# A change to a kernel

A Trainium2 kernel in raw Bass. Each change is traced through the code before it is run; then its result is given, and at the end why.

## The inputs

From the reference program:

~~~python
D_MODEL = 1024
BATCH = 1
SEQ = 512
DEPTH = 2
GRID_W = 64
CTX_LEN = 256
HEAD_DIM = 64
ATTN_HEADS = 8
KV_HEADS = 2
Q_PER_KV = ATTN_HEADS // KV_HEADS
ATTN_WIDTH = ATTN_HEADS * HEAD_DIM
KV_WIDTH = KV_HEADS * HEAD_DIM
WINDOW = 128
BLOCK = 128
FOURIER_GROUPS = 4
FOURIER_GROUP_DIM = 64
FOURIER_WIDTH = FOURIER_GROUPS * FOURIER_GROUP_DIM
CONV_GROUPS = 4
CONV_WIDTH = 256
CONV_TAPS = 3
MIX_WIDTH = ATTN_WIDTH + FOURIER_WIDTH + CONV_WIDTH
PROJ_SIZES = (ATTN_WIDTH, KV_WIDTH, KV_WIDTH, ATTN_WIDTH,
              FOURIER_WIDTH, FOURIER_WIDTH,
              CONV_WIDTH, CONV_WIDTH, CONV_WIDTH, CONV_WIDTH)
PROJ_WIDTH = 2 * ATTN_WIDTH + 2 * KV_WIDTH + 2 * FOURIER_WIDTH + 4 * CONV_WIDTH
ROPE_FREQS = HEAD_DIM // 4
ROPE_BASE = 10000.0
NORM_EPS = 1e-6
A_HEADS = 6
A_PAIRS = ((128, 1), (512, 4), (2048, 16))
B_HEADS = 4
B_QK_DIM = 32
B_V_DIM = 2 * B_QK_DIM
C_HEADS = 6
C_Q_LORA = 256
C_KV_LORA = 128
C_NOPE = 64
C_ROPE = 32
C_V = 64
ROPE_THETA = 10000.0
def setup_inputs(seed=0):
    out = dict(first_inputs(seed))
    for name, value in second_inputs(seed + 1).items():
        if name != "x":
            out[name + "_2"] = value
    return out
def setup_inputs(seed=0):
    import zlib
    import numpy as np
    out = dict(_drawn_inputs(seed))
    spreads = {}
    factors = {'b_mod': 2.918,
     'sink': 8.0,
     'conv_b': 8.0,
     'q_norm_g_2': 8.0,
     'kv_norm_g_2': 8.0,
     'diff_lambda_2': 7.142,
     'subln_g_2': 6.466}
    for name, (base, spread) in spreads.items():
        noise = np.random.default_rng([zlib.crc32(name.encode()), seed]).standard_normal(out[name].shape)
        drawn = base * np.exp(spread * noise) if base else spread * noise
        out[name] = __import__('jax').numpy.asarray(drawn.astype(out[name].dtype))
    for name, factor in factors.items():
        out[name] = (out[name] * factor).astype(out[name].dtype)
    return out
~~~

## The kernel

This version passes the check below. Parts that the changes do not touch are left out, as marked.

~~~python
from contextlib import ExitStack
import numpy as np
import concourse.bass as bass
from concourse import mybir
F32 = mybir.dt.float32
F32R = mybir.dt.float32r
ALU = mybir.AluOpType
ACT = mybir.ActivationFunctionType
AX_X = mybir.AxisListType.X
P = 128
D = 1024
KD = D // P
SEQ, CTX, DEPTH = 512, 256, 2
XT, CT = SEQ // P, CTX // P
TOK = SEQ + CTX
NT = XT + CT
# ... lines 17 to 33 left out
class Signal:
    def __init__(self, nc, ctx, seen, name):
        self.sem = ctx.enter_context(nc.semaphore(name))
        self.seen = seen.setdefault(name, {})
        self.count = 0
    def nth(self, key, by=1):
        self.count += by
        self.seen[key] = self.count
        return by
    def name_latest(self, key):
        self.seen[key] = self.count
    def at(self, key):
        return self.seen.get(key, 1)
    def after(self, key):
        return self.sem, self.at(key)
# ... lines 49 to 103 left out
def _program(nc, I, out, seen):
    ctx = ExitStack()
    with ctx:
        base = -(-nc.sbuf_base // 64) * 64
        names = {}
        def at(name, shape, off, dt=F32):
            n = 4 * int(np.prod(shape[1:]))
            assert base + off + n <= nc.sbuf_usable_end, (name, off, n)
            names[name] = (off, n)
            return nc.alloc_sbuf_tensor_at(name, shape, dt, offset=base + off)
# ... lines 114 to 122 left out
        ident = put("ident", [P, P])
# ... lines 124 to 129 left out
        mod = put("mod", [P, 2, 24])
        mod_a = put("mod_a", [P, 2, KD])
# ... lines 132 to 141 left out
        res = put("res", [P, XT, D])
        res_c_at = off
        res_c = put("res_c", [P, CT, D])
        ph = off
        h_hi = put("h_hi", [P, KD, TOK], F32R)
        h_lo = put("h_lo", [P, KD, TOK], F32R)
        mix_at = off
        q1 = put("q1", [P, 4, TOK])
        k1 = put("k1", [P, TOK])
        ga = put("ga", [P, 4, TOK])
        gf = put("gf", [P, 2, TOK])
        cz = put("cz", [P, 2, TOK])
        cb = put("cb", [P, 2, TOK])
        v1 = put("v1", [P, NT, P])
        uf_at = off
# ... lines 157 to 166 left out
        mod_row = put("mod_row", [4, 2, 256])
# ... lines 168 to 173 stand in the diff
        four = at("four", [P, 2, 2, TOK], names["h_hi"][0] + 4 * 4 * TOK)
        conv_y = at("conv_y", [P, 2, TOK], names["h_lo"][0] + 4 * 4 * TOK)
        sc = at("sc", [P, 4, 5 * P + 8], names["h_hi"][0])
        pt = at("pt", [P, 2, 5 * P], names["h_lo"][0])
        k_twice = at("k_twice", [P, KVH, TOK], names["h_lo"][0] + 4 * 2 * 5 * P, F32R)
        k_lo = [at(f"k_lo{g}", [P, TOK], names[where][0], F32R) for g, where in enumerate(("cos1", "k1"))]
        assert names["sin1"][0] == names["cos1"][0] + names["cos1"][1] and 4 * TOK <= names["cos1"][1] + names["sin1"][1]
# ... lines 181 to 184 left out
        y1 = at("y1", [P, NT, D], mix_at)
# ... lines 186 to 233 left out
        ps = ctx.enter_context(nc.psum_tensor("ps", [P, 8, 512], F32))
# ... lines 235 to 257 left out
        s_hi = Signal(nc, ctx, seen, "hi")
        s_hi_c = Signal(nc, ctx, seen, "hi_c")
# ... lines 260 to 271 left out
        s_lo = Signal(nc, ctx, seen, "lo")
        s_lo_c = Signal(nc, ctx, seen, "lo_c")
        s_mixed = Signal(nc, ctx, seen, "mixed")
        s_mm = Signal(nc, ctx, seen, "mm")
        s_mod = Signal(nc, ctx, seen, "mod")
        s_mod_c = Signal(nc, ctx, seen, "mod_c")
        s_mod_out = Signal(nc, ctx, seen, "mod_out")
        s_mod_row = Signal(nc, ctx, seen, "mod_row")
        s_mod_x = Signal(nc, ctx, seen, "mod_x")
        s_normed = Signal(nc, ctx, seen, "normed")
        s_nt = Signal(nc, ctx, seen, "nt")
# ... lines 283 to 286 left out
        s_proj = Signal(nc, ctx, seen, "proj")
# ... lines 288 to 300 left out
        s_scores = Signal(nc, ctx, seen, "scores")
        s_cond_in = Signal(nc, ctx, seen, "cond_in")
        s_mod_in = Signal(nc, ctx, seen, "mod_in")
        s_ctx_turned = Signal(nc, ctx, seen, "ctx_turned")
        s_side = Signal(nc, ctx, seen, "side")
        s_silu = Signal(nc, ctx, seen, "silu")
        s_ssq = Signal(nc, ctx, seen, "ssq")
        s_stored = Signal(nc, ctx, seen, "stored")
# ... lines 309 to 327 left out
        s_x_final = Signal(nc, ctx, seen, "x_final")
        s_x_landed = [Signal(nc, ctx, seen, f"x_landed{i}") for i in range(3)]
        s_xn = Signal(nc, ctx, seen, "xn")
        s_xt = Signal(nc, ctx, seen, "xt")
        s_y = Signal(nc, ctx, seen, "y")
        s_y_gated = Signal(nc, ctx, seen, "y_gated")
# ... lines 334 to 444 left out
        VB = []
# ... lines 446 to 456 left out
        def units1(l):
            u = []
            for h in range(HEADS):
                b = HD * (h // 4)
                for i in range(XT + (CT if l < DEPTH - 1 else 0)):
# ... lines 462 to 468 left out
                    both, g = q_parts[:, h % 2, P * i:P * i + P], h // 4
# ... lines 470 to 541 left out
        for step in range(STEPS):
# ... lines 543 to 555 left out
        def _(sp):
            for n, (what, loads, _) in enumerate(stream):
# ... lines 558 to 586 left out
                if n in (2, 3):
                    t = 2 * (n - 2)
                    sp.dma_start(res[:, t:t + 2, :], I["x"][0, t * P:(t + 2) * P, :].rearrange("(t p) d -> p t d", p=P)).then_inc(s_x_landed[n - 2].sem, 16)
                if n == 4:
                    sp.dma_start(res_c[:], I["ctx"][0].rearrange("(t p) d -> p t d", p=P)).then_inc(s_x_landed[2].sem, 16)
            for t in range(XT):
                sp.wait_ge(s_x_final.sem, s_x_final.at((2 * DEPTH - 1, t)))
                sp.dma_start(out[0, P * t:P * t + P, :], res[:, t, :]).then_inc(s_stored.sem, 16)
            sp.wait_ge(s_stored.sem, 16 * XT)
        @block.gpsimd
        def _(pool):
            pool.memset(ones[:], 1.0).then_inc(s_ones.sem, s_ones.nth(0))
            pool.memset(wf[:], 0.0).then_inc(s_wf_zero.sem, s_wf_zero.nth(0))
            def tile_lo_part(i, p):
# ... lines 601 to 605 left out
                                   ALU.subtract).then_inc(s_tile_lo.sem, s_tile_lo.nth((what, p)))
                s_tile_lo.name_latest(what)
            def ctx_lo(l, k):
                pool.wait_ge(s_hi_c.sem, s_hi_c.at((l, k)))
                pool.tensor_tensor(h_lo[:, k, SEQ:], tmp_x[:, k, :], h_hi[:, k, SEQ:].bitcast(F32),
                                   ALU.subtract).then_inc(s_lo_c.sem, s_lo_c.nth((l, k)))
            for m in range(3):
                for k in (2 * m, 2 * m + 1):
                    ctx_lo(0, k)
# ... lines 615 to 618 left out
            ctx_lo(0, 7)
# ... lines 620 to 631 stand in the diff
                    R = slice(HD, QC)
                    pool.wait_ge(s_kr_parts.sem, s_kr_parts.at(what[0]))
                    pool.wait_ge(s_tile_lo.sem, s_tile_lo.at(splits[i - 1]))
                    pool.tensor_tensor(kc[R, 0, :], qr[R, 1, :], tmp_c[R, 1, :], ALU.add).then_inc(s_kr_all.sem, s_kr_all.nth((what[0], 0)))
# ... lines 636 to 642 left out
        def _(act):
            todo = list(splits)
            def split_next(halves=(0, 1)):
                if not todo:
                    return
                what = todo[0]
                i = split_at[what]
                for n in halves:
                    if n == 0:
                        if i >= SPLIT:
                            act.wait_ge(s_mm.sem, s_mm.at(("tile", splits[i - SPLIT])))
                        wait_landed(act, what)
                    a, b = HALF * n, min(HALF * n + HALF, width(what))
                    if a < b:
                        act.activation(w_hi[:, i % SPLIT, a:b], raw_of(what)[:, a:b], ACT.Copy).then_inc(s_tile_hi.sem, s_tile_hi.nth((what, n)))
                    if n == 1:
                        s_tile_hi.name_latest(what)
                        todo.pop(0)
            def root(key, a, n):
                act.wait_ge(s_var.sem, s_var.at(key))
                act.activation(rstd[:, a:a + n], ssq[:, a:a + n], ACT.Sqrt).then_inc(s_root.sem, s_root.nth(key))
            def squares(l, t):
                src = res[:, t, :] if t < XT else res_c[:, t - XT, :]
                act.activation(xn[:, t, :], src, ACT.Square, accum_out=ssq[:, 8 + t:9 + t]).then_inc(s_ssq.sem, s_ssq.nth((l, "pre", t)))
# ... lines 667 to 701 left out
            for dst, src in cond_vectors:
                act.dma_start(dst, src).then_inc(s_cond_in.sem, 16)
            for dst, src in vectors[0:4]:
                act.dma_start(dst, src).then_inc(s_vectors.sem, 16)
# ... lines 706 to 708 left out
            act.activation(cond_hl[:, :, 0:2], cond[:], ACT.Copy).then_inc(s_cond_hi.sem, s_cond_hi.nth(0))
            def first_row(i):
                act.wait_ge(s_mm.sem, s_mm.at(("tile", FIRST[i])))
                if i >= 2:
                    act.wait_ge(s_mod.sem, s_mod.at(FIRST[i - 2]))
                act.activation(mod_row[0:2, i % 2, :], ps[0:2, ROW_BANK[i], 0:256], ACT.Copy).then_inc(s_mod_row.sem, s_mod_row.nth(FIRST[i]))
            def ctx_hi(l, k):
                act.wait_ge(s_mod_c.sem, s_mod_c.at((l, k)))
                act.activation(h_hi[:, k, SEQ:], tmp_x[:, k, :], ACT.Copy).then_inc(s_hi_c.sem, s_hi_c.nth((l, k)))
            def first_rows(m):
# ... lines 719 to 732 stand in the diff
            squares(0, 0)
            squares(0, 1)
            first_row(2)
            act.wait_ge(s_x_landed[1].sem, 16)
            squares(0, 2)
            first_row(3)
            root((0, "pre", "x"), 8, XT)
            act.wait_ge(s_x_landed[2].sem, 16)
            squares(0, 4)
            root((0, "pre", "ctx"), 8 + XT, CT)
# ... lines 743 to 791 stand in the diff
                for g in range(nt // 2):
                    act.wait_ge(s_mm.sem, s_mm.at((l, ("uf",), g, 0)))
                    act.activation(uf_hi[:, 2 * g:2 * g + 2, :].rearrange("p t c -> p (t c)"),
                                         ps[:, (6, 7, 5)[g], :], ACT.Copy).then_inc(s_uf_hi.sem, s_uf_hi.nth((l, g)))
                split_next()
                for part, n in ((0, XT), (1, CT)):
                    act.wait_ge(s_v_turned.sem, s_v_turned.at((l, part)))
                    act.activation(v1[:, XT * part:XT * part + n, :].rearrange("p t c -> p (t c)"),
                                   ps[:, 6 + part, 0:n * P], ACT.Copy).then_inc(s_v_out.sem, s_v_out.nth((l, part)))
# ... lines 801 to 833 left out
                                             ACT.Copy).then_inc(s_four_out.sem, s_four_out.nth((l, i, "ctx")))
# ... lines 835 to 860 left out
                for t in range(nt):
                    act.wait_ge(s_gated.sem, s_gated.at((l, t)))
                    act.activation(h_hi[:, 0:4, P * t:P * t + P],
                                         tmp_m[:, t % 2, :].rearrange("p (c n) -> p c n", c=4), ACT.Copy).then_inc(s_hi.sem, s_hi.nth((l, "m", t)))
                act.wait_ge(s_lo.sem, s_lo.at((l, "m", nt - 1)))
                split_next()
                for t in range(nt):
                    act.wait_ge(s_mm.sem, s_mm.at((l, "out", 0, t)))
                    act.activation(y1[:, t, 0:512], ps[:, t, :], ACT.Copy).then_inc(s_y.sem, s_y.nth((l, 0, t)))
                for s in range(parts):
                    for b in range(2):
                        act.wait_ge(s_gate_mm.sem, s_gate_mm.at((l, s, b)))
# ... lines 873 to 901 stand in the diff
                        root((l, "post", t), t, 1)
                    split_next()
                    evict(2)
                    root((l, "post", 2), 2, 1)
# ... lines 906 to 910 left out
            for l in range(DEPTH):
# ... lines 912 to 926 left out
                for what, dst, scale in (("bq", bq, -32 ** -0.5), ("bk", bk, 1.0)):
                    for c in range(2):
# ... lines 929 to 931 left out
                        for m in range(4):
                            for other in (0, 2 if what == "bq" else 1):
                                to = 32 * ((m + other) % 4)
                                act.activation(dst[to:to + 32, 4 * c + m, :], ps[32 * m:32 * m + 32, BB[what][c], :], ACT.Copy,
                                               scale=scale).then_inc(s_b_hi.sem, s_b_hi.nth((y, what, c, m, other > 0)))
# ... lines 937 to 1055 left out
        def _(pe):
            emptied = {b: s_ones.after(0) for b in range(8)}
            def begin(what):
                i = split_at[what] % SPLIT
                return w_hi[:, i, :], w_lo[:, i, :]
# ... lines 1061 to 1066 left out
            def left(what):
                s_mm.name_latest(("tile", what))
            def mm3(o, lhs, rhs, first, last):
                pe.matmul(o, lhs[1], rhs[0], start=first, stop=False)
                pe.matmul(o, lhs[0], rhs[1], start=False, stop=False)
# ... lines 1072 to 1084 stand in the diff
                for g in range(2):
                    b = bank_of(y, what, t) + g
                    pe.wait_ge(*emptied[b])
                    emptied[b] = s_lo.after((y, what, t, g))
                    for c in range(4):
                        m = pe.transpose(ps[:, b, P * c:P * c + P], res[:, t, P * (4 * g + c):P * (4 * g + c) + P], ident[:])
                    m.then_inc(turned.sem, turned.nth((y, t, g)))
            def paired():
                return [(0, 0), (1, 0), (0, 1), (1, 1), (2, 0), (3, 0), (2, 1), (3, 1)]
            def mod(what):
# ... lines 1095 to 1165 left out
            pe.transpose(ps[:, 7, 0:16], vec[0:16, :], ident[0:16, 0:16]).then_inc(s_vec_mm.sem, s_vec_mm.nth(0))
# ... lines 1167 to 1169 left out
            def first_mod(i):
# ... lines 1171 to 1177 left out
                left(what)
            def first_turn(i):
                pe.wait_ge(s_mod_row.sem, s_mod_row.at(FIRST[i]))
# ... lines 1181 to 1222 stand in the diff
            pe.wait_ge(s_vectors.sem, 16 * len(vectors))
            pe.transpose(ps[:, 2, 0:NV], vec[0:NV, :], ident[0:NV, 0:NV]).then_inc(s_vec_mm.sem, s_vec_mm.nth(1))
# ... lines 1225 to 1229 left out
            first_turn(2)
# ... lines 1231 to 1274 stand in the diff
                    if (k, part) in lo_seen:
                        return
                    lo_seen.add((k, part))
                    if part == 0:
# ... lines 1279 to 1288 stand in the diff
                        for k in range(KD):
                            need((l, *what), 256 * (k + 1))
                            rows_ready(k, part)
                            m = mm3(ps[:, b, 0:n], both_parts(w, lambda r: r[:, k, P * c:P * c + P]),
                                    both_parts(H, lambda r: r[:, k, a:a + n]), k == 0, k == KD - 1)
                        m.then_inc(s_mm.sem, s_mm.nth((l, what, c, part)))
                    n_fm += 1
                def tm(o, t, what, w, c0, n):
                    w = both_parts(w, lambda r: r.rearrange("p (k c) -> p k c", k=KD))
                    for k in range(KD):
                        need(what, 256 * (k + 1))
# ... lines 1300 to 1310 stand in the diff
                        pe.wait_ge(*emptied[b])
                        emptied[b] = s_rr.after(0)
# ... lines 1313 to 1320 stand in the diff
                pe.wait_ge(*emptied[6])
                emptied[6] = s_wf_m.after(l)
                for i, m_ in enumerate((dft_ccos, dft_csin)):
                    m = pe.matmul(ps[:, 6, 256 * i:256 * i + 256], m_[:], wf[:, l, :, :], start=True, stop=True)
                m.then_inc(s_wf_mm.sem, s_wf_mm.nth(l))
                w = begin((l, "uf"))
                for g in range(nt // 2):
# ... lines 1328 to 1332 left out
                    m.then_inc(s_mm.sem, s_mm.nth((l, ("uf",), g, 0)))
                left((l, "uf"))
                for part, t0, n in ((0, 0, XT), (1, XT, CT)):
                    pe.wait_ge(s_proj.sem, s_proj.at((l, ("kv",), 1, part)))
# ... lines 1337 to 1389 left out
                        pe.wait_ge(s_four_out.sem, s_four_out.at((l, 1, c if part == 0 else "ctx")))
# ... lines 1391 to 1417 left out
                for kh in (1, 0):
                    w = both_parts(begin((l, "out", 0, kh)), lambda r: r.rearrange("p (k c) -> p k c", k=4))
                    for t in range(nt):
# ... lines 1421 to 1423 left out
                        else:
                            pe.wait_ge(s_lo.sem, s_lo.at((l, "m", t)))
# ... lines 1426 to 1438 left out
                for s in range(parts):
                    pe.wait_ge(s_diag.sem, s_diag.at((l, s)))
                    for b in range(2):
                        pe.wait_ge(*emptied[6 + b])
# ... lines 1443 to 1449 stand in the diff
                        pe.wait_ge(*emptied[t])
# ... lines 1451 to 1454 left out
                                both_parts(ws[kh], lambda r: r[:, k, :]), kh == 0 and k == 0, kh == 1 and k == 3)
# ... lines 1456 to 1461 stand in the diff
                    pe.wait_ge(*emptied[b])
                    emptied[b] = until
                    w = both_parts(w, lambda r: r.rearrange("p (k c) -> p k c", k=KD))
                    for k in range(KD):
                        need(what, 256 * (k + 1))
                        m = mm3(ps[:, b, :], both_parts(w, lambda r: r[:, k, P * c:P * c + P]),
                                both_parts(G, lambda r: r[:, k, :]), k == 0, k == KD - 1)
                    m.then_inc(s_mm.sem, s_mm.nth(key))
# ... lines 1470 to 1473 left out
                for t, kh in ((0, 0), (1, 0), (0, 1), (1, 1), (2, 0), (2, 1), (3, 0), (3, 1)):
# ... lines 1475 to 1477 left out
                    pe.wait_ge(s_lo.sem, s_lo.at((y, "t", t, kh)))
# ... lines 1479 to 1715 left out
        def _(dve):
            V = nc.vector
            def step(ins):
                ins.then_inc(s_dve_step.sem, s_dve_step.nth("latest"))
                dve.wait_ge(s_dve_step.sem, s_dve_step.count)
# ... lines 1721 to 1723 left out
            def lo_part(dst, src, hi, key, wait_key):
                dve.wait_ge(s_hi.sem, s_hi.at(wait_key))
                V.tensor_tensor(dst, src, hi.bitcast(F32), ALU.subtract).then_inc(s_lo.sem, s_lo.nth(key))
# ... lines 1727 to 1769 left out
            def mods_out(l, a, b, key):
                dve.wait_ge(s_mod.sem, s_mod.at((l, "mod", b // 2 - 1)))
                for s in range(2):
                    p_ = ps[:, 7, 256 + 64 * l + 2 * a:256 + 64 * l + 2 * b].rearrange("p (c s) -> p s c", s=2)[:, s, :]
                    m = V.tensor_tensor(mod[:, s, a:b], p_, vec_t[:, VB[l]["b_mod"] + a:VB[l]["b_mod"] + b], ALU.add)
# ... lines 1775 to 1777 left out
                dve.wait_ge(s_mod_out.sem, s_mod_out.at(key))
# ... lines 1779 to 1785 stand in the diff
            def pre_norm(l, t):
                inverse((l, "pre", t), 8 + t, 1)
                src = res[:, t, :] if t < XT else res_c[:, t - XT, :]
                V.tensor_scalar(xn[:, t, :], src, rstd[:, 8 + t:9 + t], None, ALU.mult).then_inc(s_xn.sem, s_xn.nth((l, t)))
# ... lines 1790 to 1793 left out
            def first_in(i):
                j = FIRST[i][2]
                dve.wait_ge(s_mod.sem, s_mod.at(FIRST[i]))
                V.tensor_tensor(mod[:, :, 2 * j:2 * j + 2], ps[:, ROW_BANK[i], 256:260].rearrange("p (c s) -> p s c", s=2),
                                vec_t[:, VB[0]["b_mod"] + 2 * j:VB[0]["b_mod"] + 2 * j + 2].unsqueeze(1).broadcast_to((P, 2, 2)),
                                ALU.add).then_inc(s_mod_in.sem, s_mod_in.nth((0, "row", i)))
# ... lines 1800 to 1813 left out
            def first_rows(m):
                for k in (2 * m, 2 * m + 1):
                    dve.wait_ge(s_mod_x.sem, s_mod_x.at((0, k)))
                    lo_part(h_lo[:, k, 0:SEQ], tmp_n[:, k % 3, :], h_hi[:, k, 0:SEQ], (0, "n", k), (0, "n", k))
# ... lines 1818 to 1827 left out
                    dve.wait_ge(s_ssq.sem, s_ssq.at((0, "pre", t)))
                V.tensor_scalar(ssq[:, 8 + t0:8 + t0 + n], ssq[:, 8 + t0:8 + t0 + n], 1.0 / D, EPS, ALU.mult,
                                ALU.add).then_inc(s_var.sem, s_var.nth((0, "pre", key)))
# ... lines 1831 to 1852 left out
            first_rows(2)
            first_in(7)
            first_shift(3)
            first_rows(3)
            for l in range(DEPTH):
# ... lines 1858 to 1875 stand in the diff
# ... lines 1876 to 1879 left out
                for g in range(nt // 2):
# ... lines 1881 to 1885 left out
                for i in range(5):
                    x_ = q1[:, i, 0:SEQ] if i < 4 else k1[:, 0:SEQ]
# ... lines 1888 to 1890 left out
                    V.tensor_tensor(x_, x_, tmp_p[:, i % 2, 0:SEQ], ALU.add).then_inc(s_roped.sem, s_roped.nth((l, i)))
                n_fm = 6 + 6
# ... lines 1893 to 1904 left out
                cw, bias = VB[l]["conv_w"], VB[l]["conv_b"]
# ... lines 1906 to 1957 left out
                dve.wait_ge(s_lo.sem, s_lo.at((l, "m", nt - 1)))
                for s in range(parts):
                    step(V.tensor_tensor(mod_g[:, s, :], mod[:, s, 16:24], vec_t[:, VB[l]["g_post"]:VB[l]["g_post"] + KD], ALU.mult))
                    for c in range(KD):
                        m = V.tensor_scalar(diag[:, s, c, :], ident[:], mod_g[:, s, c:c + 1], None, ALU.mult).then_inc(s_diag.sem, s_diag.nth((l, s)))
                def post_var(t):
                    dve.wait_ge(s_ssq.sem, s_ssq.at((l, "post", t)))
                    V.tensor_scalar(ssq[:, t:t + 1], ssq[:, t:t + 1], 1.0 / D, EPS, ALU.mult, ALU.add).then_inc(s_var.sem, s_var.nth((l, "post", t)))
                def post_norm(t):
                    s = 0 if t < XT else 1
                    x_ = res[:, t, :] if t < XT else res_c[:, t - XT, :]
                    inverse((l, "post", t), t, 1)
# ... lines 1970 to 1990 stand in the diff
                        post_norm(t)
# ... lines 1992 to 1996 left out
            for l in range(DEPTH):
# ... lines 1998 to 2000 left out
                V.tensor_scalar(ssq[:, 4:8], ssq[:, 4:8], 1.0 / 128, EPS, ALU.mult, ALU.add).then_inc(s_var.sem, s_var.nth((y, "c")))
# ... lines 2002 to 2110 left out
                def residual(n, ch, t, key, bank):
                    dve.wait_ge(s_mm.sem, s_mm.at(key))
                    x_ = res[:, t, 512 * ch:512 * ch + 512]
# ... lines 2114 to 2162 left out
    seen = {}
# ... lines 2164 to 2169 left out
~~~

## The check

Each version is built for the chip and then run in the instruction-level simulator with its race detector on. The run must end, and the outputs must be finite and agree with the reference within bounds. A version can fail by a data race, a semaphore race, a deadlock, NaN or inf, wrong values, a read of memory that it has not written, or a refusal by the build. The simulator fills memory that was never written with NaN and refuses most reads of bytes that still belong to an earlier tile. The race detector takes semaphore waits and drains, with what follows from them, as order. Queue order serves between TensorE's matmuls and transposes, except in the row-tile case below; on another engine it does not order a compute instruction's write after an earlier compute instruction's read, whatever the distance. It also counts as data races, when nothing orders them, two engines on one PSUM bank and 32-partition quadrant, reads included; two matmuls from different row tiles of one tiling mode into one bank and quadrant; and two Pool instructions in which different Q7 cores both read or both write the same 16 partitions, the cores being counted from each operand's start partition. A wait on an engine's compute instruction covers its earlier compute instructions. Most reads of SBUF or PSUM bytes last written under another tensor's name are refused, padding included.

## Change 1, to the kernel above

~~~diff
--- before.py
+++ after.py
@@ -168,6 +168,8 @@
         fold = put("fold", [4, 2])
         xn = at("xn", [P, NT, D], mix_at)
         tmp_n = at("tmp_n", [P, 3, SEQ], names["cz"][0])
+        tmp_n1 = at("tmp_n1", [P, 4, SEQ], uf_at + 4 * D)
+        assert 4 * D + 16 * SEQ <= 4 * NT * 512
         tmp_x = at("tmp_x", [P, KD, CTX], names["cb"][0])
         assert names["cb"][1] + names["v1"][1] >= 4 * KD * CTX
         tmp_p = at("tmp_p", [P, 2, TOK], names["ga"][0])
@@ -620,12 +622,7 @@
             for i, what in enumerate(splits):
                 if i == 0:
                     continue
-                if what == (1, "q", 0):
-                    for t in range(NT - 1):
-                        x_ = res[:, t, :] if t < XT else res_c[:, t - XT, :]
-                        pool.wait_ge(s_y_gated.sem, s_y_gated.at((0, t)))
-                        pool.tensor_tensor(x_, x_, y1[:, t, :], ALU.add).then_inc(s_x_final.sem, s_x_final.nth((0, t)))
-                if what == (1, "kv"):
+                if what == (1, "uf"):
                     for k in range(KD):
                         ctx_lo(1, k)
                 if what[1:] == ("o", 0, 0):
@@ -719,14 +716,26 @@
                 for k in (2 * m, 2 * m + 1):
                     act.wait_ge(s_mod_x.sem, s_mod_x.at((0, k)))
                     act.activation(h_hi[:, k, 0:SEQ], tmp_n[:, k % 3, :], ACT.Copy).then_inc(s_hi.sem, s_hi.nth((0, "n", k)))
-            def first_ctx(m):
-                act.wait_ge(s_ctx_turned.sem, s_ctx_turned.at(m))
+            def shift_rows(k):
+                act.wait_ge(s_nt.sem, s_nt.at((1, k)))
+                if k == 0:
+                    act.wait_ge(s_mod_in.sem, s_mod_in.at((1, "all")))
+                if k >= 4:
+                    act.wait_ge(s_lo.sem, s_lo.at((1, "n", k - 4)))
+                act.activation(tmp_n1[:, k % 4, :], ps[:, k % 4, :], ACT.Identity, scale=mod_a[:, 0, k:k + 1],
+                               bias=mod[:, 0, k:k + 1]).then_inc(s_mod_x.sem, s_mod_x.nth((1, k)))
+                act.wait_ge(s_mod_x.sem, s_mod_x.at((1, k)))
+                act.activation(h_hi[:, k, 0:SEQ], tmp_n1[:, k % 4, :], ACT.Copy).then_inc(s_hi.sem, s_hi.nth((1, "n", k)))
+            def first_ctx(l, m):
+                b = 3 if l == 0 else 4 + m % 2
+                act.wait_ge(s_ctx_turned.sem, s_ctx_turned.at((l, m)))
+                if l == 0:
+                    act.wait_ge(s_mod_in.sem, s_mod_in.at((0, m)))
                 for k in (2 * m, 2 * m + 1):
-                    act.wait_ge(s_mod_in.sem, s_mod_in.at((0, m)))
-                    act.activation(tmp_x[:, k, :], ps[:, 3, CTX * (k % 2):CTX * (k % 2) + CTX], ACT.Identity, scale=mod_a[:, 1, k:k + 1],
-                                   bias=mod[:, 1, k:k + 1]).then_inc(s_mod_c.sem, s_mod_c.nth((0, k)))
+                    act.activation(tmp_x[:, k, :], ps[:, b, CTX * (k % 2):CTX * (k % 2) + CTX], ACT.Identity, scale=mod_a[:, 1, k:k + 1],
+                                   bias=mod[:, 1, k:k + 1]).then_inc(s_mod_c.sem, s_mod_c.nth((l, k)))
                 for k in (2 * m, 2 * m + 1):
-                    ctx_hi(0, k)
+                    ctx_hi(l, k)
             first_row(0)
             first_row(1)
             act.wait_ge(s_x_landed[0].sem, 16)
@@ -743,49 +752,51 @@
             first_row(4)
             first_rows(0)
             first_row(5)
-            first_ctx(0)
+            first_ctx(0, 0)
             first_rows(1)
             first_row(6)
             split_next()
-            first_ctx(1)
+            first_ctx(0, 1)
             first_rows(2)
             first_row(7)
-            first_ctx(2)
+            first_ctx(0, 2)
             first_rows(3)
-            first_ctx(3)
+            first_ctx(0, 3)
             split_next()
             for l in range(DEPTH):
                 both = l < DEPTH - 1
                 nt, nc_ = (NT, TOK) if both else (XT, SEQ)
                 parts = 2 if both else 1
-                if l > 0:
-                    for k in range(KD):
-                        act.wait_ge(s_mod_x.sem, s_mod_x.at((l, k)))
-                        act.activation(tmp_x[:, k, :], ps[:, 4 + k % 2, 0:CTX], ACT.Identity, scale=mod_a[:, 1, k:k + 1],
-                                       bias=mod[:, 1, k:k + 1]).then_inc(s_mod_c.sem, s_mod_c.nth((l, k)))
-                        act.activation(h_hi[:, k, 0:SEQ], tmp_n[:, k % 3, :], ACT.Copy).then_inc(s_hi.sem, s_hi.nth((l, "n", k)))
-                        if k > 0:
-                            ctx_hi(l, k - 1)
-                    ctx_hi(l, KD - 1)
                 n_fm = 0
-                def fm(what, c, func, dst, scale=1.0, n_parts=parts):
+                def fm(what, c, func, dst, scale=1.0, which=range(parts)):
                     nonlocal n_fm
-                    for part in range(n_parts):
+                    for part in which:
                         act.wait_ge(s_mm.sem, s_mm.at((l, what, c, part)))
                         b, n, a = (n_fm % 4, SEQ, 0) if part == 0 else (4 + n_fm % 2, CTX, SEQ)
                         if (l, what) == (0, ("q", 0)):
                             b = 4 + 2 * part + c
+                        if (l, what) == (1, ("q", 0)):
+                            b = 6 + c
                         act.activation(dst[:, a:a + n], ps[:, b, 0:n], func, scale=scale).then_inc(s_proj.sem, s_proj.nth((l, what, c, part)))
                     n_fm += 1
                 for j in range(2):
                     for c in range(2):
                         fm(("q", j), c, ACT.Copy, q1[:, 2 * j + c, :], scale=-HD ** -0.5)
+                        if l > 0 and j == 0:
+                            first_ctx(1, 2 * c)
+                            first_ctx(1, 2 * c + 1)
                     split_next()
                 if l == 0:
                     act.wait_ge(s_rr.sem, s_rr.at(0))
                     act.dma_start(row, rr[:]).then_inc(s_bias_row.sem, 16)
-                fm(("kv",), 0, ACT.Copy, k1[:], n_parts=2)
-                fm(("kv",), 1, ACT.Copy, cb[:, 0, :], n_parts=2)
+                if l == 0:
+                    fm(("kv",), 0, ACT.Copy, k1[:], which=(0, 1))
+                    fm(("kv",), 1, ACT.Copy, cb[:, 0, :], which=(0, 1))
+                else:
+                    for part in range(2):
+                        n_fm = 4
+                        fm(("kv",), 0, ACT.Copy, k1[:], which=(part,))
+                        fm(("kv",), 1, ACT.Copy, cb[:, 0, :], which=(part,))
                 split_next()
                 if l == 0:
                     act.wait_ge(s_bias_row.sem, 16)
@@ -873,29 +884,52 @@
                         act.activation(gate_b[:, s, 512 * b:512 * b + 512], ps[:, 6 + b, :], ACT.Copy).then_inc(s_gate_b.sem, s_gate_b.nth((l, s)))
                 split_next()
                 def evict(t):
+                    y_out(t)
+                    y_square(t)
+                def y_out(t):
                     act.wait_ge(s_mm.sem, s_mm.at((l, "out", 1, t)))
                     act.activation(y1[:, t, 512:1024], ps[:, t, :], ACT.Copy).then_inc(s_y.sem, s_y.nth((l, 1, t)))
+                def y_square(t):
                     act.wait_ge(s_y.sem, s_y.at((l, 1, t)))
                     if t > 0:
                         act.wait_ge(s_ssq.sem, s_ssq.at((l, "post", t - 1)))
                     act.activation(junk[:], y1[:, t, :], ACT.Square, accum_out=ssq[:, t:t + 1]).then_inc(s_ssq.sem, s_ssq.nth((l, "post", t)))
                 if both:
-                    for st in range(nt + 3):
-                        t = st - 1
-                        if 0 <= t < nt:
-                            root((l, "post", t), t, 1)
-                        t = st
-                        if t < nt:
-                            evict(t)
-                        t = st - 2
-                        if 0 <= t < NT:
-                            act.wait_ge(s_x_final.sem, s_x_final.at((l, t)))
-                            squares(l + 1, t)
-                        t = st - 3
-                        if t >= 0:
-                            root((l + 1, "pre", t), 8 + t, 1)
+                    def x_square(t):
+                        act.wait_ge(s_x_final.sem, s_x_final.at((l, t)))
+                        squares(l + 1, t)
+                    for t in range(2):
+                        evict(t)
+                        root((l, "post", t), t, 1)
+                    for t in range(2):
+                        x_square(t)
+                        root((l + 1, "pre", t), 8 + t, 1)
+                    for t in range(2, XT):
+                        evict(t)
+                        root((l, "post", t), t, 1)
+                        x_square(t)
+                        root((l + 1, "pre", t), 8 + t, 1)
                     split_next()
-                    split_next()
+                    y_out(4)
+                    shift_rows(0)
+                    shift_rows(1)
+                    y_square(4)
+                    root((l, "post", 4), 4, 1)
+                    shift_rows(2)
+                    y_out(5)
+                    shift_rows(3)
+                    y_square(5)
+                    root((l, "post", 5), 5, 1)
+                    shift_rows(4)
+                    shift_rows(5)
+                    x_square(4)
+                    root((l + 1, "pre", 4), 12, 1)
+                    shift_rows(6)
+                    shift_rows(7)
+                    split_next((0,))
+                    x_square(5)
+                    root((l + 1, "pre", 5), 13, 1)
+                    split_next((1,))
                 else:
                     for t in range(2):
                         evict(t)
@@ -1072,13 +1106,8 @@
                 return pe.matmul(o, lhs[0], rhs[0], start=False, stop=last)
             def both_parts(pair, f):
                 return f(pair[0]), f(pair[1])
-            def staggered(n):
-                order = [(t, 0) for t in range(3)]
-                for t in range(n):
-                    order.append((t, 1))
-                    if t + 3 < n:
-                        order.append((t + 3, 0))
-                return order
+            def two_by_two():
+                return [(0, 0), (1, 0), (0, 1), (1, 1), (2, 0), (2, 1), (3, 0), (3, 1), (4, 0), (5, 0), (4, 1), (5, 1)]
             G = (g_hi, g_lo)
             def turn_rows(turned, ready, before, y, what, t):
                 pe.wait_ge(ready.sem, ready.at((before, t)))
@@ -1181,42 +1210,43 @@
                 for c in range(2):
                     m = pe.matmul(ps[:, ROW_BANK[i], 256 + 2 * c:258 + 2 * c], mod_row[0:2, i % 2, P * c:P * c + P], fold[0:2, :], start=True, stop=True)
                 m.then_inc(s_mod.sem, s_mod.nth(FIRST[i]))
-            def turn_x(m):
-                for k in (2 * m, 2 * m + 1):
-                    pe.wait_ge(*emptied[k % 2])
-                    emptied[k % 2] = s_mod_x.after((0, k))
-                    for t in range(XT):
-                        if k == 0:
-                            pe.wait_ge(s_xn.sem, s_xn.at((0, t)))
-                        x = pe.transpose(ps[:, k % 2, P * t:P * t + P], xn[:, t, P * k:P * k + P], ident[:])
-                    x.then_inc(s_nt.sem, s_nt.nth((0, k)))
-            def turn_ctx(m):
-                pe.wait_ge(*emptied[3])
-                emptied[3] = s_mod_c.after((0, 2 * m + 1))
+            def turn_x(l, k):
+                b = k % (2, 4)[l]
+                pe.wait_ge(*emptied[b])
+                emptied[b] = s_mod_x.after((l, k))
+                for t in range(XT):
+                    if k == 0:
+                        pe.wait_ge(s_xn.sem, s_xn.at((l, t)))
+                    x = pe.transpose(ps[:, b, P * t:P * t + P], xn[:, t, P * k:P * k + P], ident[:])
+                x.then_inc(s_nt.sem, s_nt.nth((l, k)))
+            def turn_ctx(l, m):
+                b = 3 if l == 0 else 4 + m % 2
+                pe.wait_ge(*emptied[b])
+                emptied[b] = s_mod_c.after((l, 2 * m + 1))
                 for k in (2 * m, 2 * m + 1):
                     for t in range(XT, NT):
                         if k == 0:
-                            pe.wait_ge(s_xn.sem, s_xn.at((0, t)))
-                        x = pe.transpose(ps[:, 3, CTX * (k % 2) + P * (t - XT):CTX * (k % 2) + P * (t - XT) + P], xn[:, t, P * k:P * k + P], ident[:])
-                x.then_inc(s_ctx_turned.sem, s_ctx_turned.nth(m))
-            def first_rows(k):
-                what = (0, "q", 0)
+                            pe.wait_ge(s_xn.sem, s_xn.at((l, t)))
+                        x = pe.transpose(ps[:, b, CTX * (k % 2) + P * (t - XT):CTX * (k % 2) + P * (t - XT) + P], xn[:, t, P * k:P * k + P], ident[:])
+                x.then_inc(s_ctx_turned.sem, s_ctx_turned.nth((l, m)))
+            def q0_rows(l, k):
+                what = (l, "q", 0)
                 w = both_parts(begin(what), lambda r: r.rearrange("p (k c) -> p k c", k=KD))
                 need(what, 256 * (k + 1))
-                for part, n, a in ((0, SEQ, 0), (1, CTX, SEQ)):
+                for part, n, a in ((0, SEQ, 0), (1, CTX, SEQ))[0:2 - l]:
                     if part == 0:
-                        pe.wait_ge(s_lo.sem, s_lo.at((0, "n", k)))
+                        pe.wait_ge(s_lo.sem, s_lo.at((l, "n", k)))
                     else:
-                        pe.wait_ge(s_lo_c.sem, s_lo_c.at((0, k)))
+                        pe.wait_ge(s_lo_c.sem, s_lo_c.at((l, k)))
                     for c in range(2):
-                        b = 4 + 2 * part + c
+                        b = 4 + 2 * part + c if l == 0 else 6 + c
                         if k == 0:
                             pe.wait_ge(*emptied[b])
-                            emptied[b] = s_proj.after((0, ("q", 0), c, part))
+                            emptied[b] = s_proj.after((l, ("q", 0), c, part))
                         m = mm3(ps[:, b, 0:n], both_parts(w, lambda r: r[:, k, P * c:P * c + P]),
                                 both_parts((h_hi, h_lo), lambda r: r[:, k, a:a + n]), k == 0, k == KD - 1)
                         if k == KD - 1:
-                            m.then_inc(s_mm.sem, s_mm.nth((0, ("q", 0), c, part)))
+                            m.then_inc(s_mm.sem, s_mm.nth((l, ("q", 0), c, part)))
                 if k == KD - 1:
                     left(what)
             first_mod(0)
@@ -1231,44 +1261,36 @@
             first_mod(3)
             first_turn(3)
             first_mod(4)
-            turn_x(0)
+            turn_x(0, 0)
+            turn_x(0, 1)
             first_turn(4)
             first_mod(5)
-            turn_x(1)
-            turn_ctx(0)
+            turn_x(0, 2)
+            turn_x(0, 3)
+            turn_ctx(0, 0)
             first_turn(5)
             first_mod(6)
-            turn_x(2)
-            turn_ctx(1)
+            turn_x(0, 4)
+            turn_x(0, 5)
+            turn_ctx(0, 1)
             first_turn(6)
             first_mod(7)
-            turn_ctx(2)
+            turn_ctx(0, 2)
             first_turn(7)
-            first_rows(0)
-            turn_x(3)
-            first_rows(1)
-            turn_ctx(3)
+            q0_rows(0, 0)
+            turn_x(0, 6)
+            turn_x(0, 7)
+            q0_rows(0, 1)
+            turn_ctx(0, 3)
             for k in range(2, KD):
-                first_rows(k)
+                q0_rows(0, k)
             pe.wait_ge(s_cond_hi.sem, s_cond_hi.at(0))
             pe.wait_ge(s_cond_lo.sem, s_cond_lo.at(0))
             for l in range(DEPTH):
                 both = l < DEPTH - 1
                 nt, nc_ = (NT, TOK) if both else (XT, SEQ)
                 parts = 2 if both else 1
-                if l > 0:
-                    for k in range(KD):
-                        pe.wait_ge(*emptied[k % 4])
-                        emptied[k % 4] = s_mod_x.after((l, k))
-                        pe.wait_ge(*emptied[4 + k % 2])
-                        emptied[4 + k % 2] = s_mod_c.after((l, k))
-                        for t in range(NT):
-                            if k == 0:
-                                pe.wait_ge(s_xn.sem, s_xn.at((l, t)))
-                            o = ps[:, k % 4, P * t:P * t + P] if t < XT else ps[:, 4 + k % 2, P * (t - XT):P * (t - XT) + P]
-                            m = pe.transpose(o, xn[:, t, P * k:P * k + P], ident[:])
-                        m.then_inc(s_nt.sem, s_nt.nth((l, k)))
-                n_fm = 0 if l > 0 else 2
+                n_fm = 2
                 H = (h_hi, h_lo)
                 lo_seen = set()
                 def rows_ready(k, part):
@@ -1279,10 +1301,10 @@
                         pe.wait_ge(s_lo.sem, s_lo.at((l, "n", k)))
                     else:
                         pe.wait_ge(s_lo_c.sem, s_lo_c.at((l, k)))
-                def fm(what, c, w, until, n_parts=parts):
+                def fm(what, c, w, until, which=range(parts)):
                     nonlocal n_fm
                     w = both_parts(w, lambda r: r.rearrange("p (k c) -> p k c", k=KD))
-                    for part in range(n_parts):
+                    for part in which:
                         b, n, a = (n_fm % 4, SEQ, 0) if part == 0 else (4 + n_fm % 2, CTX, SEQ)
                         pe.wait_ge(*emptied[b])
                         emptied[b] = until.after((l, what, c, part))
@@ -1300,11 +1322,13 @@
                         m = mm3(o, both_parts(H, lambda r: r[:, k, P * t:P * t + P]),
                                 both_parts(w, lambda r: r[:, k, c0:c0 + n]), k == 0, k == KD - 1)
                     return m
-                for j in range(2) if l > 0 else (1,):
-                    w = begin((l, "q", j))
-                    for c in range(2):
-                        fm(("q", j), c, w, s_proj)
-                    left((l, "q", j))
+                w = begin((l, "q", 1))
+                fm(("q", 1), 0, w, s_proj)
+                if l > 0:
+                    for m_ in range(KD // 2):
+                        turn_ctx(1, m_)
+                fm(("q", 1), 1, w, s_proj)
+                left((l, "q", 1))
                 if l == 0:
                     pe.wait_ge(s_consts.sem, 16 * len(consts))
                     for b in (6, 7):
@@ -1313,8 +1337,14 @@
                     pe.matmul(ps[0:A_HEADS + B_HEADS, 6, :], table[:], hot[:, 0:SEQ], start=True, stop=True)
                     pe.matmul(ps[0:A_HEADS + B_HEADS, 7, 0:P], table[:], hot[:, SEQ:SEQ + P], start=True, stop=True).then_inc(s_rr_mm.sem, s_rr_mm.nth(0))
                 w = begin((l, "kv"))
-                fm(("kv",), 0, w, s_proj, 2)
-                fm(("kv",), 1, w, s_proj, 2)
+                if l == 0:
+                    fm(("kv",), 0, w, s_proj, (0, 1))
+                    fm(("kv",), 1, w, s_proj, (0, 1))
+                else:
+                    for part in range(2):
+                        n_fm = 4
+                        fm(("kv",), 0, w, s_proj, (part,))
+                        fm(("kv",), 1, w, s_proj, (part,))
                 left((l, "kv"))
                 if l == 0:
                     pe.wait_ge(s_wf_landed.sem, 16 * (2 * DEPTH + 2))
@@ -1443,7 +1473,7 @@
                         emptied[6 + b] = s_gate_b.after((l, s))
                         pe.matmul(ps[:, 6 + b, :], ones[:], diag[:, s, 4 * b:4 * b + 4, :], start=True, stop=True).then_inc(s_gate_mm.sem, s_gate_mm.nth((l, s, b)))
                 ws = []
-                for t, kh in staggered(nt) if both else paired():
+                for t, kh in two_by_two() if both else paired():
                     if len(ws) == kh:
                         ws.append(both_parts(begin((l, "out", 1, kh)), lambda r: r.rearrange("p (k c) -> p k c", k=4)))
                     if kh == 0:
@@ -1456,6 +1486,15 @@
                     m.then_inc(s_mm.sem, s_mm.nth((l, "out", 1, t) if kh else (l, "out half", 1, t)))
                     if t == nt - 1:
                         left((l, "out", 1, kh))
+                    if both and (t, kh) == (4, 1):
+                        for k in range(4):
+                            turn_x(1, k)
+                if both:
+                    for k in range(4):
+                        q0_rows(1, k)
+                        turn_x(1, 4 + k)
+                    for k in range(4, KD):
+                        q0_rows(1, k)
             for l in range(DEPTH):
                 y = DEPTH + l
                 def fm(b, what, w, c, until, key):
@@ -1779,7 +1818,8 @@
             def scale_and_shift(l):
                 g = vec_t[:, VB[l]["g_pre"]:VB[l]["g_pre"] + KD]
                 for s in range(2):
-                    step(V.scalar_tensor_tensor(mod_a[:, s, :], mod[:, s, KD:2 * KD], 1.0, g, ALU.add, ALU.mult))
+                    V.scalar_tensor_tensor(mod_a[:, s, :], mod[:, s, KD:2 * KD], 1.0, g, ALU.add, ALU.mult).then_inc(s_mod_in.sem, s_mod_in.nth((l, "all")))
+                dve.wait_ge(s_mod_in.sem, s_mod_in.at((l, "all")))
             def pre_var(l, t):
                 dve.wait_ge(s_ssq.sem, s_ssq.at((l, "pre", t)))
                 V.tensor_scalar(ssq[:, 8 + t:9 + t], ssq[:, 8 + t:9 + t], 1.0 / D, EPS, ALU.mult, ALU.add).then_inc(s_var.sem, s_var.nth((l, "pre", t)))
@@ -1858,18 +1898,6 @@
                 both = l < DEPTH - 1
                 nt, nc_ = (NT, TOK) if both else (XT, SEQ)
                 parts = 2 if both else 1
-                for st in range(KD + 2) if l > 0 else ():
-                    k = st
-                    if k < KD:
-                        dve.wait_ge(s_nt.sem, s_nt.at((l, k)))
-                        if k >= 3:
-                            dve.wait_ge(s_lo.sem, s_lo.at((l, "n", k - 3)))
-                        V.tensor_scalar(tmp_n[:, k % 3, :], ps[:, k % 4, :], mod_a[:, 0, k:k + 1], mod[:, 0, k:k + 1],
-                                        ALU.mult, ALU.add).then_inc(s_mod_x.sem, s_mod_x.nth((l, k)))
-                    k = st - 2
-                    if k >= 0:
-                        dve.wait_ge(s_mod_x.sem, s_mod_x.at((l, k)))
-                        lo_part(h_lo[:, k, 0:SEQ], tmp_n[:, k % 3, :], h_hi[:, k, 0:SEQ], (l, "n", k), (l, "n", k))
                 if l == 0:
                     dve.wait_ge(s_consts.sem, 16 * len(consts))
                     dve.wait_ge(s_rr_mm.sem, s_rr_mm.at(0))
@@ -1970,21 +1998,38 @@
                     dve.wait_ge(s_gate_b.sem, s_gate_b.at((l, s)))
                     V.scalar_tensor_tensor(y1[:, t, :], y1[:, t, :], rstd[:, t:t + 1], gate_b[:, s, :],
                                            ALU.mult, ALU.mult).then_inc(s_y_gated.sem, s_y_gated.nth((l, t)))
-                    if not both or t == nt - 1:
-                        dve.wait_ge(s_y_gated.sem, s_y_gated.at((l, t)))
-                        if both:
-                            dve.wait_ge(s_x_final.sem, s_x_final.at((l, t - 1)))
-                        V.tensor_tensor(x_, x_, y1[:, t, :], ALU.add).then_inc(s_x_final.sem, s_x_final.nth((l, t)))
+                    dve.wait_ge(s_y_gated.sem, s_y_gated.at((l, t)))
+                    V.tensor_tensor(x_, x_, y1[:, t, :], ALU.add).then_inc(s_x_final.sem, s_x_final.nth((l, t)))
+                def next_lo(k):
+                    lo_part(h_lo[:, k, 0:SEQ], tmp_n1[:, k % 4, :], h_hi[:, k, 0:SEQ], (1, "n", k), (1, "n", k))
                 if both:
-                    for st in range(nt + 3):
-                        if st < nt:
-                            post_var(st)
-                        if 0 <= st - 1 < nt:
-                            post_norm(st - 1)
-                        if 0 <= st - 2 < NT:
-                            pre_var(l + 1, st - 2)
-                        if st - 3 >= 0:
-                            pre_norm(l + 1, st - 3)
+                    for t in range(2):
+                        post_var(t)
+                        post_norm(t)
+                    for t in range(2):
+                        pre_var(l + 1, t)
+                        pre_norm(l + 1, t)
+                    for t in range(2, XT):
+                        post_var(t)
+                        post_norm(t)
+                        pre_var(l + 1, t)
+                        pre_norm(l + 1, t)
+                    next_lo(0)
+                    next_lo(1)
+                    post_var(4)
+                    post_norm(4)
+                    next_lo(2)
+                    next_lo(3)
+                    post_var(5)
+                    post_norm(5)
+                    next_lo(4)
+                    next_lo(5)
+                    pre_var(l + 1, 4)
+                    pre_norm(l + 1, 4)
+                    next_lo(6)
+                    next_lo(7)
+                    pre_var(l + 1, 5)
+                    pre_norm(l + 1, 5)
                 else:
                     for t in range(nt):
                         post_var(t)
~~~

### Trace

1. Hunks in order.
 - Allocation: `tmp_n1` [P,4,512], 8192 bytes at `uf_at + 4096`.
 - Pool: five layer-0 residual adds are removed; `ctx_lo(1,k)` moves from before `(1,"kv")` to before `(1,"uf")`.
 - ACT helpers: `shift_rows(k)` reads banks k%4, writes `tmp_n1` and `h_hi`, and increments `s_mod_x` and `s_hi`. `first_ctx(l,m)` uses banks 3 or 4+m%2.
 - ACT layer loop: the layer-1 head is removed, `fm` takes `which`, and kv in layer 1 runs part 0 then part 1 with `n_fm = 4`.
 - ACT tail: `evict` is split, with the next layer's shifts interleaved.
 - PE: `two_by_two`, `turn_x(l,k)`, `turn_ctx(l,m)`, `q0_rows(l,k)`; layer-1 x transposes and q0 move into layer 0's tail.
 - DVE: `scale_and_shift` increments `s_mod_in`; the layer-1 shift is removed; all residual adds and `next_lo` are on DVE.

2. Space of `tmp_n1`. The assert gives 4*1024 + 16*512 = 12288 against 4*6*512 = 12288. It holds exactly. The first 4096 bytes are left free; the placement of `junk` is on an omitted line. Every element of `tmp_n1[:, k % 4, :]` is written by ACT before `next_lo(k)` reads it. For k=4, ACT waits for `s_lo.at((1,"n",0))` before reusing slot 0. That closes slot reuse.

3. Operands of `shift_rows`: ACT reads fp32 PSUM with [P,1] scale and bias, which the Trainium skill allows. The wait on `s_mod_in.at((1,"all"))` at k=0 covers `mod_a`. ACT waits on `s_mod_x` before the `h_hi` copy, which is meant to close that read-after-write.

4. Order of `two_by_two`: twelve pairs, each t in 0..5 once with kh 0 and once with kh 1, kh 0 first. `len(ws) == kh` fires at (0,0) and (0,1). Tile release at t == 5 comes at (5,0) and (5,1). After (4,1), `turn_x(1,0..3)` uses banks 0..3 with `emptied` waits. q0 accumulates in banks 6 and 7, distinct from out banks 0..5. This closes.

5. Residual adds. `s_x_final` previously counted Pool for t=0..4 and then DVE; now DVE makes all increments. `dve.wait_ge(s_y_gated...)` precedes each add. ACT's `x_square(t)` waits for `s_x_final` before overwriting `xn[:, t]`, which shares bytes with `y1[:, t]`. This closes.

6. Does each semaphore's numbering match execution? `Signal.nth` does `self.count += by; self.seen[key] = self.count`. It is one counter per signal, advanced in the order in which engine bodies are written: sp, gpsimd, act, pe, dve. A signal raised by several engines therefore needs its increments to happen in that order where a wait names a number short of the total. The old `s_x_final` did: Pool's 1..5, then DVE's 6, with an explicit wait on t-1.

7. `s_mod_x` after the change. ACT's `shift_rows(k)` executes `s_mod_x.nth((1, k))`, k=0..7. Who raises (0,k)? ACT's printed `first_rows` only waits: `act.wait_ge(s_mod_x.sem, s_mod_x.at((0, k)))`. ACT's printed opening calls are `squares`, `root`, `first_row`, `first_rows`, `first_ctx` and `split_next`; their bodies contain no layer-0 x shift. The source is PSUM banks 0 and 1, which Pool cannot read by the Trainium skill's PSUM page, and PE has no SBUF write port. That leaves DVE, whose `first_shift` is called there. Its body is left out, but elimination gives the engine.

8. Numbers. Before: the removed DVE head raised (1,k), so DVE made all sixteen increments, (0,k) = 1..8 and (1,k) = 9..16. After: the ACT body is traced first, so (1,0)..(1,7) = 1..8. DVE's layer-0 increments are traced later, so (0,0)..(0,7) = 9..16. The second use of `seen` does not help, because the order is the same and the numbers repeat.

9. Execution. The first layer-0 shift raises the semaphore to 1. ACT's `first_rows(0)` waits for `s_mod_x.at((0,0))` = 9. DVE's `first_rows` also waits for 9 at k=0 before its `lo_part`. PE's `turn_x(0,2)` waits for `emptied[0]`, `s_mod_x.after((0,0))`, again 9. Layer 0 can raise it to at most 8, even if every shift ran. ACT's own increments lie behind its blocked wait. Can anything else reach 9? No other printed increment of `s_mod_x` exists. The wait is unsatisfiable.

10. Would the inverse trace order save it? Only if the DVE body were traced before ACT. The `act` body stands before `pe` and `dve` in the source and their functions use shared counters, so the printed order stands.

11. Other shared signals. `s_mod_in` is raised by DVE in `first_in` and `scale_and_shift`. `s_mod_c`, `s_hi` and `s_hi_c` stay on ACT. `s_nt` and `s_ctx_turned` stay on PE, and `s_lo` on DVE. In these the engine order equals the trace order; only `s_mod_x` crosses engines out of order.

12. Layer-1 kv. `fm(("kv",), 1, ..., cb[:, 0, :], which=(0,))` writes `cb[:, 0, 0:512]`, bytes 0..2047 of `cb`, which are `tmp_x` rows k=0 and 1. Pool's `ctx_lo(1,0)` and `ctx_lo(1,1)` read those bytes. PE's part-0 kv waits for `s_lo` through `rows_ready`, not `s_lo_c`. The part that waits for `s_lo_c` now comes after. Could a Pool weight signal order it? The kv weight's low part now precedes `ctx_lo(1,k)` in Pool's list, so it does not. No printed wait puts Pool's read before ACT's write, so a data race is possible there. It lies far later than layer 0.

13. Weighing. The numbering of `s_mod_x` blocks ACT, DVE and PE in layer 0 on every schedule. The kv overwrite is second and is never reached. The forecast is a hang at the first waits on `s_mod_x` for (0,0), about 9 demanded and at most 8 obtainable.

Verdict before the run: it deadlocks (chance of passing: 4 in 100).

### Result

The version deadlocked.

~~~text
DeadlockException: Deadlock detected!
simulate(): machine quiescent with 35 timeline(s) still parked — deadlock:
  core 0 I-1557: parked on SemWait { wait: SyncWait { sync_type: semaphore, id: 142, ant_name: Some("mod_x"), wait_mode: sem_ge_imm, wait_value: Some(9), wait_reg: None }, receive_overhead_ns: 8 }
  core 0 I-16703: parked on SemWait { wait: SyncWait { sync_type: semaphore, id: 142, ant_name: Some("mod_x"), wait_mode: sem_ge_imm, wait_value: Some(9), wait_reg: None }, receive_overhead_ns: 11 }
  core 0 I-190: parked on SemWait { wait: SyncWait { sync_type: semaphore, id: 137, ant_name: Some("mm"), wait_mode: sem_ge_imm, wait_value: Some(7), wait_reg: None }, receive_overhead_ns: 0 }
  core 0 I-4479: parked on SemWait { wait: SyncWait { sync_type: semaphore, id: 142, ant_name: Some("mod_x"), wait_mode: sem_ge_imm, wait_value: Some(9), wait_reg: None }, receive_overhead_ns: 29 }
[cut]
~~~

## Trying a fix

Steps 6 to 9 found it: three of the printed waits on `mod_x` demand 9, the number of (0,0), and layer 0 gives at most 8. `mm` at 7 likely follows. Each raising engine needs its own signal. Step 12's overwrite of `tmp_x` needs a wait on `s_lo_c`.

~~~diff
--- before.py
+++ after.py
@@ -281,4 +281,5 @@
         s_mod_row = Signal(nc, ctx, seen, "mod_row")
         s_mod_x = Signal(nc, ctx, seen, "mod_x")
+        s_mod_x1 = Signal(nc, ctx, seen, "mod_x1")
         s_normed = Signal(nc, ctx, seen, "normed")
         s_nt = Signal(nc, ctx, seen, "nt")
@@ -724,6 +725,6 @@
                     act.wait_ge(s_lo.sem, s_lo.at((1, "n", k - 4)))
                 act.activation(tmp_n1[:, k % 4, :], ps[:, k % 4, :], ACT.Identity, scale=mod_a[:, 0, k:k + 1],
-                               bias=mod[:, 0, k:k + 1]).then_inc(s_mod_x.sem, s_mod_x.nth((1, k)))
-                act.wait_ge(s_mod_x.sem, s_mod_x.at((1, k)))
+                               bias=mod[:, 0, k:k + 1]).then_inc(s_mod_x1.sem, s_mod_x1.nth((1, k)))
+                act.wait_ge(s_mod_x1.sem, s_mod_x1.at((1, k)))
                 act.activation(h_hi[:, k, 0:SEQ], tmp_n1[:, k % 4, :], ACT.Copy).then_inc(s_hi.sem, s_hi.nth((1, "n", k)))
             def first_ctx(l, m):
@@ -797,4 +798,5 @@
                         n_fm = 4
                         fm(("kv",), 0, ACT.Copy, k1[:], which=(part,))
+                        act.wait_ge(s_lo_c.sem, s_lo_c.at((1, 1)))
                         fm(("kv",), 1, ACT.Copy, cb[:, 0, :], which=(part,))
                 split_next()
@@ -1214,5 +1216,5 @@
                 b = k % (2, 4)[l]
                 pe.wait_ge(*emptied[b])
-                emptied[b] = s_mod_x.after((l, k))
+                emptied[b] = (s_mod_x, s_mod_x1)[l].after((l, k))
                 for t in range(XT):
                     if k == 0:
~~~

Layer 0 on `s_mod_x` and layer 1 on `s_mod_x1` each count 1 to 8 on one engine. The `s_lo_c` wait puts Pool's reads of `tmp_x` rows 0 and 1, and through `s_hi_c` ACT's, before the `cb` write. Pool reaches them after the kv low part, which needs nothing later from ACT. One more semaphore is taken. The chief risk is a hidden overlap of `tmp_n1` with left-out tensors, or the order of weight splits. Chance of passing: 76 in 100.

The patched version passed the check.

The pass confirms that `s_mod_x1` ends the wait for 9; the patched version was not run on a chip. The patch cures the fault. The sentence that each raising engine needs its own signal is too strict: one signal may serve several engines if waits make their increments execute in the order in which they are numbered, as the old `s_x_final` did. In part 0, ACT's eviction of layer 1's kv with `c` = 1 now waits for Pool's `ctx_lo(1, 1)`, since it overwrites the rows that Pool reads. No run tested that wait alone, so its need is not proven. In part 1 it adds nothing, since PE has already waited for `s_lo_c`. The forecast's order of weight splits rested on left-out lines.

## Why change 1 failed

The deciding rule is the counter in `Signal.nth`: it numbers increments in the order in which the engine bodies are traced, and a wait holds the number so given. Before the change DVE made every `s_mod_x` increment, layer 0 first, so trace order and execution order agreed. A chip would hang as well (not run), since its semaphore cannot reach 9 either.

The trace in hindsight. Steps 7 to 9 decided it, and they hold. Step 7 reached DVE by elimination because the body of `first_shift` is left out; the value 9 agrees with it. Step 8's two passes over `seen` rest on left-out lines.

Step 12's second fault was not reached by the first run. Its arithmetic holds: `cb[:, 0, 0:512]` is 2048 bytes, which is rows 0 and 1 of `tmp_x` at 1024 bytes each. The patched version orders that write after `ctx_lo(1, 1)` by the wait on `s_lo_c`; no run shows whether the check would have failed without it.

To carry over. When increments of a signal numbered at trace time move to another engine, list every engine that raises it and compare the order in which the engine bodies are traced with the order in which the increments execute. A later layer's increments traced first push the earlier layer's wait values up by their number, and out of reach where too few increments can execute before the wait.
